# The schedule of the residual transposes into the DRAM accumulator, and the form of the shared-term accumulate DMA in the FFN down projection

A Trainium2 kernel in Tile, reviewed for correctness before it was run.

## The reference

~~~python
import math
import jax, jax.numpy as jnp
from jax import lax
import numpy as np
D_MODEL = 2048
BATCH = 1
SEQ = 512
DEPTH = 1
D_MIX = D_MODEL
D_A = D_MIX // 2
D_B = D_MIX - D_A
N_HEADS_A = 8
HD_A = D_A // N_HEADS_A
N_GROUPS_B = 8
CHUNK = 128
CONV_W = 3
EMB_DIM = 33
N_BANDS = (EMB_DIM - 1) // 2
FILTER_ORDER = 64
DECAY_TARGET = 1e-2
FAST_DECAY_PCT = 0.3
SLOW_DECAY_PCT = 1.5
D_FF = 5504
D_IN = 2 * D_A + 3 * D_B
EPS = 1e-6
kernel_name = "hybrid_sgu_hyena_convglu_encoder"
def rms_norm(x, g):
    xf = x.astype(jnp.float32)
    y = xf * lax.rsqrt(jnp.mean(xf * xf, axis=-1, keepdims=True) + EPS)
    return (y * g.astype(jnp.float32)).astype(x.dtype)
def dwconv3(x, w, b):
    xp = jnp.pad(x, ((0, 0), (1, 1), (0, 0)))
    return xp[:, :-2] * w[0] + xp[:, 1:-1] * w[1] + xp[:, 2:] * w[2] + b
def positional_features(L):
    t = jnp.linspace(0.0, 1.0, L, dtype=jnp.float32)[:, None]
    w = (2.0 * math.pi / L) * jnp.arange(L, dtype=jnp.float32)[:, None]
    f = jnp.linspace(1e-4, N_BANDS - 1, N_BANDS, dtype=jnp.float32)[None]
    z = jnp.concatenate([t, jnp.cos(f * w), -jnp.sin(f * w)], axis=-1)
    return z, t
def hyena_filter(L, w1, b1, w2, b2, w3, b3, freq, wout):
    f32 = jnp.float32
    z, t = positional_features(L)
    fr = freq.astype(f32)
    h = jnp.sin(fr * (z @ w1.astype(f32) + b1.astype(f32)))
    h = jnp.sin(fr * (h @ w2.astype(f32) + b2.astype(f32)))
    h = jnp.sin(fr * (h @ w3.astype(f32) + b3.astype(f32)))
    h = h @ wout.astype(f32)
    max_decay = math.log(DECAY_TARGET) / FAST_DECAY_PCT
    min_decay = math.log(DECAY_TARGET) / SLOW_DECAY_PCT
    deltas = jnp.abs(jnp.linspace(min_decay, max_decay, D_B, dtype=f32))
    window = jnp.exp(-t * jnp.concatenate([deltas, deltas])[None])
    h = h * window
    h_fwd, h_bwd = h[:, :D_B], h[:, D_B:]
    k = jnp.concatenate([h_fwd, jnp.zeros((1, D_B), f32), h_bwd[:0:-1]], axis=0)
    l1 = jnp.sum(jnp.abs(k), axis=0, keepdims=True)
    return k / (l1 + EPS)
def bidir_long_conv(v, k):
    L = v.shape[1]
    V = jnp.fft.rfft(v.astype(jnp.float32), n=2 * L, axis=1)
    K = jnp.fft.rfft(k, n=2 * L, axis=0)
    return jnp.fft.irfft(V * K[None], n=2 * L, axis=1)[:, :L]
def setup_inputs(seed: int = 0) -> dict:
    key = jax.random.key(seed)
    ks = jax.random.split(key, 32)
    def nrm(k, shape, scale):
        return jax.random.normal(k, shape, jnp.float32) * scale
    def gain(k, shape):
        return 1.0 + 0.02 * jax.random.normal(k, shape, jnp.float32)
    Dp = DEPTH
    return {
        "x": nrm(ks[0], (BATCH, SEQ, D_MODEL), 1.0),
        "norm1_g": gain(ks[1], (Dp, D_MODEL)),
        "w_in": nrm(ks[2], (Dp, D_MODEL, D_IN), D_MODEL ** -0.5),
        "sgu_norm_g": gain(ks[3], (Dp, D_A)),
        "sgu_w": nrm(ks[4], (Dp, N_HEADS_A, CHUNK, CHUNK), CHUNK ** -0.5),
        "sgu_b": gain(ks[5], (Dp, N_HEADS_A, CHUNK)),
        "hy_conv_w": nrm(ks[6], (Dp, CONV_W, 3 * D_B), CONV_W ** -0.5),
        "hy_conv_b": nrm(ks[7], (Dp, 3 * D_B), 0.02),
        "hy_f_w1": nrm(ks[8], (Dp, EMB_DIM, FILTER_ORDER), EMB_DIM ** -0.5),
        "hy_f_b1": nrm(ks[9], (Dp, FILTER_ORDER), 0.1),
        "hy_f_w2": nrm(ks[10], (Dp, FILTER_ORDER, FILTER_ORDER), FILTER_ORDER ** -0.5),
        "hy_f_b2": nrm(ks[11], (Dp, FILTER_ORDER), 0.1),
        "hy_f_w3": nrm(ks[12], (Dp, FILTER_ORDER, FILTER_ORDER), FILTER_ORDER ** -0.5),
        "hy_f_b3": nrm(ks[13], (Dp, FILTER_ORDER), 0.1),
        "hy_f_freq": gain(ks[14], (Dp, FILTER_ORDER)),
        "hy_f_wout": nrm(ks[15], (Dp, FILTER_ORDER, 2 * D_B), FILTER_ORDER ** -0.5),
        "hy_d_skip": nrm(ks[16], (Dp, D_B), 1.0),
        "outnorm_a_g": gain(ks[17], (Dp, D_A)),
        "outnorm_b_g": gain(ks[18], (Dp, D_B)),
        "w_out": nrm(ks[19], (Dp, D_MIX, D_MODEL), D_MIX ** -0.5),
        "norm2_g": gain(ks[20], (Dp, D_MODEL)),
        "ffn_w_up": nrm(ks[21], (Dp, D_MODEL, 2 * D_FF), D_MODEL ** -0.5),
        "ffn_dw_w": nrm(ks[22], (Dp, CONV_W, D_FF), CONV_W ** -0.5),
        "ffn_dw_b": nrm(ks[23], (Dp, D_FF), 0.02),
        "ffn_w_down": nrm(ks[24], (Dp, D_FF, D_MODEL), D_FF ** -0.5),
        "final_g": gain(ks[25], (D_MODEL,)),
    }
def reference(x, norm1_g, w_in, sgu_norm_g, sgu_w, sgu_b, hy_conv_w, hy_conv_b,
              hy_f_w1, hy_f_b1, hy_f_w2, hy_f_b2, hy_f_w3, hy_f_b3, hy_f_freq,
              hy_f_wout, hy_d_skip, outnorm_a_g, outnorm_b_g, w_out, norm2_g,
              ffn_w_up, ffn_dw_w, ffn_dw_b, ffn_w_down, final_g):
    B, L, _ = x.shape
    n_chunks = L // CHUNK
    for l in range(DEPTH):
        h = rms_norm(x, norm1_g[l])
        p = h @ w_in[l]
        a_u = p[..., :D_A]
        a_v = p[..., D_A:2 * D_A]
        b_in = p[..., 2 * D_A:]
        zu = jax.nn.gelu(a_u, approximate=False)
        zv = rms_norm(jax.nn.gelu(a_v, approximate=False), sgu_norm_g[l])
        zv = zv.reshape(B, n_chunks, CHUNK, N_HEADS_A, HD_A)
        s = jnp.einsum('hij,bcjhd->bcihd', sgu_w[l], zv)
        s = s + sgu_b[l].T[None, None, :, :, None]
        y_a = zu * s.reshape(B, L, D_A)
        b_c = dwconv3(b_in, hy_conv_w[l], hy_conv_b[l])
        bx0 = b_c[..., :D_B]
        bx1 = b_c[..., D_B:2 * D_B]
        bv = b_c[..., 2 * D_B:]
        k = hyena_filter(L, hy_f_w1[l], hy_f_b1[l], hy_f_w2[l], hy_f_b2[l],
                         hy_f_w3[l], hy_f_b3[l], hy_f_freq[l], hy_f_wout[l])
        u = bv * bx1
        yc = bidir_long_conv(u, k).astype(x.dtype) + u * hy_d_skip[l]
        y_b = bx0 * yc
        merged = jnp.concatenate([rms_norm(y_a, outnorm_a_g[l]),
                                  rms_norm(y_b, outnorm_b_g[l])], axis=-1)
        x = x + merged @ w_out[l]
        h = rms_norm(x, norm2_g[l])
        gv = h @ ffn_w_up[l]
        g = dwconv3(gv[..., :D_FF], ffn_dw_w[l], ffn_dw_b[l])
        val = gv[..., D_FF:]
        x = x + (jax.nn.gelu(g, approximate=False) * val) @ ffn_w_down[l]
    return rms_norm(x, final_g)
_first_inputs = setup_inputs
def setup_inputs(seed=0):
    import zlib
    import numpy as np
    out = dict(_first_inputs(seed))
    spreads = {}
    factors = {'sgu_norm_g': 7.714,
     'sgu_b': 7.231,
     'hy_conv_b': 2.989,
     'hy_f_b1': 7.845,
     'hy_f_b2': 7.543,
     'hy_f_b3': 5.288,
     'hy_f_freq': 8.0,
     'outnorm_a_g': 5.229,
     'outnorm_b_g': 5.114,
     'norm2_g': 4.725,
     'ffn_dw_b': 6.721,
     'final_g': 2.728}
    for name, (base, spread) in spreads.items():
        noise = np.random.default_rng([zlib.crc32(name.encode()), seed]).standard_normal(out[name].shape)
        drawn = base * np.exp(spread * noise) if base else spread * noise
        out[name] = __import__('jax').numpy.asarray(drawn.astype(out[name].dtype))
    for name, factor in factors.items():
        out[name] = (out[name] * factor).astype(out[name].dtype)
    return out
_narrow_inputs = setup_inputs
def setup_inputs(seed=0):
    out = dict(_narrow_inputs(seed))
    wider = {'sgu_norm_g': 4.72, 'sgu_b': 4.7, 'outnorm_a_g': 3.3, 'outnorm_b_g': 3.33, 'final_g': 3.07}
    for name, times in wider.items():
        mean = out[name].mean()
        out[name] = (mean + times * (out[name] - mean)).astype(out[name].dtype)
    return out
_drawn_inputs = setup_inputs
def setup_inputs(seed=0):
    import zlib
    import numpy as np
    out = dict(_drawn_inputs(seed))
    spreads = {}
    factors = {}
    for name, (base, spread) in spreads.items():
        noise = np.random.default_rng([zlib.crc32(name.encode()), seed]).standard_normal(out[name].shape)
        drawn = base * np.exp(spread * noise) if base else spread * noise
        out[name] = __import__('jax').numpy.asarray(drawn.astype(out[name].dtype))
    for name, factor in factors.items():
        out[name] = (out[name] * factor).astype(out[name].dtype)
    return out
~~~

## The kernel before

This version produced NaN or inf:

~~~text
NonfiniteError: xd_5607 has 32768 nan elements, 50%
~~~

Parts that the change does not touch are left out, as marked.

~~~python
import math
from contextlib import ExitStack
from itertools import chain
import numpy as np
import concourse.bass as bass
import concourse.tile as tile
from concourse import mybir
from concourse.masks import make_identity
from concourse._compat import with_exitstack
F32 = mybir.dt.float32
F32R = mybir.dt.float32r
AF = mybir.ActivationFunctionType
ALU = mybir.AluOpType
P = 128
D = 2048
L = 512
NT = L // P
KD = D // P
DA = 1024
CB = 1024
DFF = 5504
NFF = DFF // P
EMB = 33
FO = 64
EPS = 1e-6
NH = 8
CC = 256
NCC = CB // CC
QUARTER = {0: ("11", 0, 0), 1: ("12", 0, 1), 2: ("22", 1, 1), 4: ("21", 1, 0)}
SUMS = (
# ... lines 31 to 33 left out
KS = 8
TWO_PI = 2.0 * math.pi
# ... lines 36 to 38 left out
MAGIC = 1.5 * 2.0**23
PI_F = 3.1415925
@with_exitstack
def encoder_kernel(ctx: ExitStack, tc: tile.TileContext, a: dict, out: bass.AP):
    nc = tc.nc
    ACT, DVE, POOL, PE, SP = nc.scalar, nc.vector, nc.gpsimd, nc.tensor, nc.sync
    def f32(ap):
        return ap.bitcast(F32)
    def pool(name, side=None, space=None, stack=None):
# ... lines 48 to 52 left out
        return (stack or ctx).enter_context(tc.tile_pool(**kw))
    psum = pool("psum", space=bass.MemoryType.PSUM)
    def bank(name):
        return psum.tile([P, 512], F32, tag="mm", name=name, bufs=4)
    def sbank(name):
        return psum.tile([P, 512], F32, tag="sd", name=name, bufs=4)
# ... lines 59 to 69 left out
    for gi in range(len(groups)):
        for half, kind in enumerate(("gate", "value")):
            R = [("R", kind, gi, k0) for k0 in range(KS, KD, 2)]
            U = [("U", kind, gi, u) for u in range(7)]
            S = [("S", gi - 1, half, u) for u in (0, 1, 2, 3, 5, 4, 6)] if gi else []
# ... lines 75 to 78 left out
            for n, r in zip(((0, 2, 3, 2), (2, 2, 1, 2), (1, 2, 1, 3))[2 if half and gi == last else half], R):
                ffn_order += [r] + S[:n]
                S = S[n:]
# ... lines 82 to 101 left out
    def load_raw(key):
        src, k0, nk, c0, n = key
        raw = wp.tile([P, 2, 512], F32, tag="raw", name="raw", bufs=3)
# ... lines 105 to 158 left out
    def split_to(n):
        while st_["split"] < min(n, len(plan)):
# ... lines 161 to 166 left out
            else:
                nk, n_ = (2, 512) if plan[i][0] in ("S", "U") else (plan[i][2], plan[i][4])
                hi = wp.tile([P, 2, 512], F32R, tag="hi", name="hi", bufs=3)
                lo = wp.tile([P, 2, 512], F32R, tag="lo", name="lo", bufs=3)
# ... lines 171 to 197 left out
    def pad(name, nbytes, side=None, stack=None):
        pool(name, side=side, stack=stack).tile([P, nbytes // 4], F32, name=name)
# ... lines 200 to 202 left out
    hH = Apool.tile([P, KD, L], F32R, name="hH")
    hL = Apool.tile([P, KD, L], F32R, name="hL")
    xs = ExitStack()
    xpool = pool("x", side="right", stack=xs)
    NCOL = a["cols"].shape[1]
    cols1 = const.tile([P, KD + 4], F32, name="cols1")
    ACT.dma_start(cols1, a["cols"][:, : KD + 4])
    fcol = cols1[:, KD:]
    cols = const.tile([P, NCOL], F32, name="cols")
# ... lines 212 to 216 left out
    xq = [xpool.tile([P, 4, L], F32, tag="xq", name="xq", bufs=4) for _ in range(4)]
# ... lines 218 to 229 left out
    ident = const.tile([P, P], F32, name="ident")
    make_identity(nc, ident)
    ones = const.tile([P, P], F32, name="ones")
    DVE.memset(ones, 1.0)
    nhalf = const.tile([P, 1], F32, name="nhalf")
    DVE.memset(nhalf, -0.5)
    early = const.tile([P, 1], F32, name="early")
# ... lines 237 to 240 left out
    def yl(name, dt=F32):
        return ylp.tile([P, L], dt, tag="yl", name=name, bufs=8)
# ... lines 243 to 245 left out
    def rms_col(acc, n, name):
# ... lines 247 to 250 left out
        r = const.tile([P, NT], F32, tag="rc", name=name, bufs=3)
        rsqrt(r[:, :nt], o[:, :nt], n)
        return r
    def row_of(r, name, nt=NT):
# ... lines 255 to 257 left out
        row = const.tile([P, L], F32, tag="rb", name=name, bufs=2)
# ... lines 259 to 269 left out
    ss1 = const.tile([P, NT, 2], F32, name="ss1")
# ... lines 271 to 274 left out
    def load_xn(n):
        for i in range(len(xn), n):
            xn.append(xpool.tile([P, D // 2], F32, tag="xn", name="xn", bufs=2))
# ... lines 278 to 283 left out
    khat_d = dram.tile([NCC, P, 4 * 2 * CC], F32, name="khat_d")
    rl1 = const.tile([P, CB // P], F32, name="rl1")
    fs = ExitStack()
    fm = pool("mlp", stack=fs)
    zw = fm.tile([EMB, L + FO], F32, name="zw")
    ACT.dma_start(zw, a["zw"])
    zT, fw1 = zw[:, :L], zw[:, L:]
    fw2 = fm.tile([FO, 3 * FO], F32, name="fw2")
# ... lines 292 to 299 left out
    def mlp_sin(hp, i):
        n_ = hp.shape[0]
        s = fm.tile([P, L], F32, tag="s", name="s", bufs=1)[:n_, :]
        DVE.tensor_scalar(s, hp, fcol[:n_, i : i + 1], fcol[:n_, 3:4], ALU.add, ALU.mult)
        n = fm.tile([P, L], F32, tag="n", name="n", bufs=1)[:n_, :]
# ... lines 305 to 309 left out
        h = fm.tile([P, L], F32, tag="h", name="h", bufs=1)[:n_, :]
        ACT.activation(h, s, AF.Sin)
        hcur.append(h)
    h3 = fm.tile([P, L], F32R, name="h3")
    h0 = fm.tile([P, P], F32R, name="h0")
    def mlp_out():
        h = hcur[-1]
        t = fm.tile([P, L], F32R, name="h3t")
# ... lines 318 to 343 left out
    tabH = fm.tile([P, 4, 2, P], F32R, name="tabH")
    tabL = fm.tile([P, 4, 2, P], F32R, name="tabL")
    tab_pair = load_pair(tabH, tabL, fm.tile([P, 4, 2, P], F32, name="traw"), a["fwd"], SP)
    SP.dma_start(cols, a["cols"])
    def filter_pieces(tab):
        fp = fm
        def load(c):
            wr = fp.tile([P, 2, CC], F32, tag="wr", name="wr", bufs=2)
            ACT.dma_start(wr, a["wout"][:, :, c * CC : (c + 1) * CC])
            win = fp.tile([P, NT, CC], F32, tag="win", name="win", bufs=1)
            ACT.dma_start(win, a["win"][:, :, c * CC : (c + 1) * CC])
            return wr, win
        def split_w(wr):
            wH = fp.tile([P, 2, CC], F32R, tag="wH", name="wH", bufs=1)
            wL = fp.tile([P, 2, CC], F32R, tag="wL", name="wL", bufs=1)
# ... lines 359 to 374 left out
        for c in range(NCC):
            hh = []
            for d in range(2):
                h = fp.tile([P, NT, CC], F32, tag=f"h{d}", name=f"h{d}", bufs=1)
# ... lines 379 to 393 left out
            kout = fp.tile([P, 2, 2, 2, CC], F32, tag="kh", name="kh", bufs=1)
            U = fp.tile([P, 2, 2, CC], F32, tag="U", name="U", bufs=1)
            T = fp.tile([P, 2, 2, CC], F32, tag="T", name="T", bufs=1)
            def part(op):
                s = fp.tile([P, NT, CC], F32, tag="t", name="ksum", bufs=2)
                POOL.tensor_tensor(s, hh[0], hh[1], op)
                sH = fp.tile([P, NT, CC], F32R, tag="kH", name="kH", bufs=1)
                sL = fp.tile([P, NT, CC], F32R, tag="kL", name="kL", bufs=1)
                exact_pair(sH, sL, s)
                return sH, sL
            def combine(cs, b):
                od = fp.tile([P, 512], F32, tag="od", name="od", bufs=1)
# ... lines 406 to 433 left out
            for d in range(2):
                m = fp.tile([P, NT, CC], F32, tag="t", name="mag", bufs=2)
# ... lines 436 to 438 left out
            od = fp.tile([P, 512], F32, tag="od", name="od", bufs=1)
# ... lines 440 to 449 left out
            ab = fp.tile([P, CC], F32, tag="ab", name="ab", bufs=1)
# ... lines 451 to 477 left out
    def ut(name, dt=F32, shape=None):
        return yps[0].tile(shape or [P, L], dt, tag="u", name=name, bufs=8)
    def xt(name, dt=F32, shape=None):
        return yps[0].tile(shape or [P, L], dt, tag="xb", name=name, bufs=8)
    gv = [[None] * 2 for _ in range(NT)]
    ssv = const.tile([P, NT, 2], F32, name="ssv")
    def projB(g):
        ps = [bank("pv") for _ in range(NT)]
        for k0 in range(0, KD, 2):
            hi, lo = next_unit((w_in, k0, 2, DA + g * 512, 512))
            for kk in range(2):
# ... lines 489 to 492 left out
                if k == KD - 1:
# ... lines 494 to 496 left out
                    for t in range(NT):
                        sq = mp.tile([P, 512], F32, tag="t0", name="sq", bufs=3)
# ... lines 499 to 506 left out
    def conv3(pl, ps, r, names, fb, to=None):
        w0, w1, w2_, b = (lambda i, n=n: col(*n(fb + i)) for n in names)
        es = []
        for o in ps:
            e = pl.tile([P, L], F32, tag="ev", name="ev", bufs=4)
# ... lines 512 to 516 left out
        for f, e in enumerate(es):
            d = to(f) if to else pl.tile([P, L], F32, tag="cv", name="cv", bufs=2)
# ... lines 519 to 527 left out
    def passing(name):
        return lambda f: mp.tile([P, L], F32, tag="cv", name=name, bufs=2)
# ... lines 530 to 595 left out
    r1c = const.tile([P, NT], F32, tag="rc", name="r1c", bufs=3)
# ... lines 597 to 609 left out
    sb = mp.tile([P, NH, P], F32, name="sb")
# ... lines 611 to 613 left out
    w2 = mp.tile([P, NH, 2, P], F32R, name="w2")
    go_to(49)
    raw = wp.tile([P, NH, P], F32, tag="raw", name="raw", bufs=3)
# ... lines 617 to 622 left out
    def sgu_pieces():
        rv = const.tile([P, NT], F32, name="rv")
        DVE.tensor_tensor(rv, ssv[:, :, 0], ssv[:, :, 1], ALU.add)
        rsqrt(rv, rv, DA)
        acc_a = const.tile([P, L], F32, tag="acc", name="acc_a", bufs=1)
# ... lines 628 to 642 left out
        for h in range(NH):
# ... lines 644 to 655 left out
            st = mp.tile([P, NT, P], F32, tag="t0", name="st", bufs=3)
            for half in range(2):
                tl = mp.tile([P, 2, P], F32, tag="tl", name="tl", bufs=2)
# ... lines 659 to 664 left out
            sq = mp.tile([P, 512], F32, tag="t0", name="sq", bufs=3)
# ... lines 666 to 672 left out
        for h in range(NH):
            ya = mp.tile([P, L], F32, tag="t0", name="yan", bufs=3)
            DVE.tensor_tensor(ya, au[h], ra, ALU.mult)
            H = yp.tile([P, L], F32R, tag="yh", name="yh", bufs=8)
# ... lines 677 to 695 left out
    tabH = tabp.tile([P, 4, 2, P], F32R, name="tabH")
    tabL = tabp.tile([P, 4, 2, P], F32R, name="tabL")
    invH = tabp.tile([P, 8, CC], F32R, name="invH")
    invL = tabp.tile([P, 8, CC], F32R, name="invL")
# ... lines 700 to 704 left out
    ):
        split = load_pair(H, Lo, wp.tile(list(H.shape), F32, tag="raw", name="raw", bufs=3), src)
# ... lines 707 to 715 left out
    xas = [kp.tile([P, 4, L], F32, tag=f"xa{i}", name=f"xa{i}", bufs=1) for i in range(2)]
    xbs = [kp.tile([P, 2, L], F32, tag="xb", name="xb", bufs=4) for i in range(4)]
# ... lines 718 to 737 left out
    def quad(tag):
        return dp.tile([P, 2, 2, CC], F32, tag=tag, name=tag, bufs=1)
    def flat(ap):
        return ap.rearrange("p m c -> p (m c)")
    def spl(name):
        return dp.tile([P, 4, CC], F32R, tag="spl", name=name, bufs=4)
    yb = {}
    acc_b = const.tile([P, L], F32, tag="acc", name="acc_b", bufs=1)
    conv = {}
    def load_kh(c):
        kh = dp.tile([P, 2, 2, 2 * CC], F32, tag="kh", name="kh", bufs=1)
# ... lines 749 to 762 left out
    def products(c):
        bs = conv[c].pop("b")
        G = dp.tile([P, 2, 2, 2, CC], F32, tag="G", name="G", bufs=1)
        U, T = quad("U"), quad("T")
# ... lines 767 to 786 left out
    def spectra(c, par):
        G, U, T = conv[c]["Y"]
# ... lines 789 to 856 left out
    def h2_tiles(pl, q):
        return pl.tile([P, 4, L], F32R, name=f"h2H{q}"), pl.tile([P, 4, L], F32R, name=f"h2L{q}")
    h2 = []
    def done_b(q, ps):
        ts_ = []
        for f, o in enumerate(ps):
            t = bo.tile([P, L], F32, tag="ev", name="tb", bufs=4)
# ... lines 864 to 870 left out
    def load_res():
        q = len(res)
        t = bo.tile([P, 4, L], F32, tag="res", name="res", bufs=1)
# ... lines 874 to 904 left out
    def hc_tiles(pl, i):
        return tuple(pl.tile([P, 7, 2, 256], F32R, name=f"hc{n}{i}") for n in "HL")
    def squares(q, new):
        if not ss2s:
            ss2s.append(const.tile([P, L], F32, tag="acc", name="ss2", bufs=1))
# ... lines 910 to 928 left out
    go_to(2)
    inverse(NCC - 1, 0)
    go_to(3)
    inverse(NCC - 1, 1)
    finish(NCC - 1)
    ds_.close()
    ts_k.close()
    bo = pool("bo", stack=left)
    a2s = ExitStack()
    A2 = pool("A2", side="right", stack=a2s)
    hc.append(hc_tiles(A2, 0))
    hq0 = A2.tile([P, 4, L], F32, tag="q2", name="hq0", bufs=1)
    load_res()
    go_to(5)
    rbc.append(rms_col(acc_b, 1024, "rbc"))
    go_to(7)
    rbs.append(row_of(rbc[0], "rbb"))
    def new_ev():
        return bo.tile([P, L], F32, tag="ev", name="sq2", bufs=4)
    go_to(10)
    load_res()
    for n, step in enumerate(norm2(0, hq0, by_two(new_ev()), new_ev)):
        step()
        go_to(11 + n)
    h2.extend((None, None, (A2.tile([P, 4, L], F32R, tag="q2", name="h2H2", bufs=1), A2.tile([P, 4, L], F32R, name="h2L2"))))
    go_to(18)
    load_res()
    squares(1, new_ev)
    go_to(26)
    load_res()
    for step in norm2(2, None, None, new_ev):
        step()
    go_to(32)
    left.close()
    A3 = pool("A3", side="right", stack=a2s)
    h2.append(h2_tiles(A3, 3))
    hc.append(hc_tiles(A3, 1))
    fst = ExitStack()
    ff = pool("ffn", stack=fst)
    fw = (lambda i: ("fw", i), lambda i: ("fw", NFF + i), lambda i: ("fw", 2 * NFF + i), lambda i: ("fb", i))
    r2, sets = [], {}
    xd = dram.tile([4, NT, P, 512], F32, name="xd")
    shared = dram.tile([2, 2, P, 512], F32, name="shared")
    special["raw"] = lambda: kp.tile([P, 2, 512], F32, tag="xb", name="sraw", bufs=4)
    posts, later, pieces = [], [], []
    def flush():
        while posts:
            posts.pop(0)()
        posts.extend(later)
        later.clear()
    def piece():
        if pieces:
            pieces.pop(0)()
    def hk(k):
        H, Lo = h2[k // 4]
        return H[:, k % 4, :], Lo[:, k % 4, :]
    def turn_x(k):
        o = sbank("xt")
        q, x_ = k // 4, xa(k)
        for t in range(NT):
            PE.transpose(o[:, t * P : (t + 1) * P], x_[:, t * P : (t + 1) * P], ident)
        if k % 3:
            ACT.copy(x_, o)
        else:
            DVE.tensor_copy(x_, o)
        w = xas[q] if k < 8 else xbs[k // 2 - 4]
        n = w.shape[1]
        if k % n == n - 1:
            k0 = k % 4 - (n - 1)
            for t in range(NT):
                SP.dma_start(
                    xd[q, t].rearrange("p (k c) -> p k c", k=4)[:, k0 : k0 + n], w[:, :, t * P : (t + 1) * P]
                )
    ps_of, begun = {}, set()
    gg, sums = {}, {}
    tmp = []
    def conv_pieces(gi):
        j0, nf = groups[gi]
        g = gg[gi]
        def times(f):
            DVE.tensor_tensor(g[:, f, :], g[:, f, :], r2[0], ALU.mult)
        def conv(f):
            w0, w1, w2_, b = (col(*n(j0 + f)) for n in fw)
            e, d = g[:, f, :], tmp[f % 2]
            ACT.activation(d, e, AF.Identity, bias=b, scale=w1)
            if f + 1 < nf:
                times(f + 1)
            DVE.scalar_tensor_tensor(d[:, 1:L], e[:, : L - 1], w0, d[:, 1:L], ALU.mult, ALU.add)
            DVE.scalar_tensor_tensor(d[:, : L - 1], e[:, 1:L], w2_, d[:, : L - 1], ALU.mult, ALU.add)
            ACT.activation(e, d, AF.Gelu)
            POOL.tensor_tensor(e, e, r2[0], ALU.mult)
        def start():
            times(0)
            conv(0)
        return [start] + [lambda f=f: conv(f) for f in range(1, nf)]
    def gate_out(gi):
        gg[gi] = kp.tile([P, 4, L], F32, tag="xa0", name="gg", bufs=1)
        sm = sums.pop(("gate", gi))
        for f, o in enumerate(ps_of.pop(("gate", gi))):
            DVE.tensor_tensor(gg[gi][:, f, :], sm[:, f, :], o, ALU.add)
        pieces.extend(conv_pieces(gi))
    def value_out(gi):
        while pieces:
            piece()
        g, sm = gg[gi], sums.pop(("value", gi))
        for f, o in enumerate(ps_of.pop(("value", gi))):
            DVE.tensor_tensor(sm[:, f, :], sm[:, f, :], o, ALU.add)
        nf = groups[gi][1]
        for f in range(0, nf, 2):
            fs_ = slice(f, min(f + 2, nf))
            later.append(lambda fs_=fs_: DVE.tensor_tensor(g[:, fs_, :], g[:, fs_, :], sm[:, fs_, :], ALU.mult))
        if gi < last:
            H = ff.tile([P, 7, 2, 256], F32R, tag="aH", name="aH", bufs=1)
            Lo = ff.tile([P, 7, 2, 256], F32R, tag="aL", name="aL", bufs=1)
            sets[gi] = (H, Lo)
            pieces.extend(seven(gg.pop(gi), H, Lo, by_two(tmp[0])))
    def banks_of(kind, gi):
        if (kind, gi) not in ps_of:
            ps_of[kind, gi] = [bank("pa") for _ in range(groups[gi][1])]
        return ps_of[kind, gi]
    def fresh(*bank_):
        new = bank_ not in begun
        begun.add(bank_)
        return new
    def outlet(kind, gi, done):
        if done:
            posts.append(lambda: (gate_out if kind == "gate" else value_out)(gi))
    def regular(e, hook=None):
        _, kind, gi, k0 = e
        j0, nf = groups[gi]
        hi, lo = next_unit((w_up, k0, 2, (0 if kind == "gate" else DFF) + j0 * P, nf * P), flush)
        ps = banks_of(kind, gi)
        end = gi > 0 or kind == "value"
        for kk in range(2):
            k = k0 + kk
            for f in range(nf):
                fs_ = slice(f * P, (f + 1) * P)
                bh, bl = hk(k)
                mm3(ps[f], hi[:, kk, fs_], lo[:, kk, fs_], bh, bl, fresh(kind, gi, f), end and k == KD - 1, True)
            if hook:
                hook(k)
        outlet(kind, gi, end and k0 == KD - 2)
    def upper(e):
        _, kind, gi, u = e
        nf = groups[gi][1]
        hi, lo = (by_four(w) for w in next_unit(e, flush))
        ps = banks_of(kind, gi)
        if u == 0:
            sums[kind, gi] = kp.tile([P, 4, L], F32, tag="xa1", name="sums", bufs=1)
        sm = sums[kind, gi]
        n2 = nf - 2
        first, second = slice(0, 256), slice(256, 512)
        if u in (0, 1):
            chains[kind, "ab"[u]] = by_two(sbank("u" + "ab"[u]))
        for f in range(2):
            if f >= n2 and u in (1, 2, 5):
                continue
            if u in (0, 3, 5, 1):
                o, new = chains[kind, "b" if u == 1 else "a"][:, f, :], u < 2 and f == 0
            else:
                f_ = f + 2 * (u == 2)
                o, new = ps[f_][:, (first, second)[u == 6]], fresh(kind, gi, f_)
            for j in range(4):
                cs = slice(f * P, (f + 1) * P)
                H, Lo = hc[j // 2]
                end = j == 3
                mm3(o, hi[:, j, cs], lo[:, j, cs], H[:, u, j % 2, :], Lo[:, u, j % 2, :], new and j == 0, end, True)
        def out_0():
            ACT.copy(sm[:, :2, first], chains[kind, "a"])
        def out_3():
            x_ = sm[:, 2:nf, first]
            ACT.copy(x_, chains[kind, "a"][:, :n2])
            DVE.tensor_tensor(x_, x_, chains[kind, "b"][:, :n2], ALU.add)
        def out_5():
            ACT.copy(sm[:, :2, second], chains[kind, "a"])
            DVE.tensor_tensor(sm[:, 2:nf, second], sm[:, :n2, second], chains[kind, "b"][:, :n2], ALU.add)
        if u in (0, 3, 5):
            posts.append((out_0, out_3, out_5)[(0, 3, 5).index(u)])
        outlet(kind, gi, gi == 0 and kind == "gate" and u == 6)
    chains = {}
    CHAIN = "aeeagcc"
    OUTS = ((0, 0), (1, 1), (0, 1), None, (0, 0), (1, 1), (1, 0))
    def down_out(gi, dp, u):
        st = ff.tile([P, 2, 512], F32, tag="cs", name="cs", bufs=3)
        for tp in range(2):
            ACT.copy(st[:, tp, :], chains[dp, CHAIN[u]][tp])
        def quarter(th, dh):
            return xd[dp + 2 * dh, 2 * th : 2 * th + 2]
        if u != 3:
            POOL.dma_start(quarter(*OUTS[u]).rearrange("t p c -> p t c"), st, accum_op=ALU.add)
            return
        sh = shared[dp].rearrange("t p c -> p t c")
        if gi == 0:
            SP.dma_start(sh, st)
        else:
            POOL.dma_start(sh, st, accum_op=ALU.add)
        if gi == last - 1:
            for th, dh in ((0, 1), (1, 0), (1, 1)):
                POOL.dma_start(
                    quarter(th, dh).rearrange("t p c -> (t p) c"), shared[dp].rearrange("t p c -> (t p) c"),
                    accum_op=ALU.add,
                )
    def strassen(e):
        _, gi, dp, u = e
        H, Lo = sets[gi]
        if u == 0:
            for c in "ea":
                chains[dp, c] = [sbank("s" + c) for _ in range(2)]
        elif u == 5:
            for c in "gc":
                chains[dp, c] = [sbank("s" + c) for _ in range(2)]
        hi, lo = next_unit(e, flush)
        for tp in range(2):
            ts_ = slice(tp * P, (tp + 1) * P)
            for k in range(2):
                mm3(
                    chains[dp, CHAIN[u]][tp], H[:, u, k, ts_], Lo[:, u, k, ts_], hi[:, k, :], lo[:, k, :],
                    k == 0 and u not in (2, 3, 6), k == 1, True,
                )
        posts.append(lambda: down_out(gi, dp, u))
    def new_sq():
        return ff.tile([P, L], F32, tag="aL", name="sq2", bufs=1)
    def first_hook(k):
        n = k - KS
        if n == 0:
            for step in norm2(3, None, None, new_sq):
                step()
            hq1 = ff.tile([P, 4, L], F32, tag="aH", name="hq1", bufs=1)
            rows.extend(norm2(1, hq1, ff.tile([P, 2, 256], F32, tag="cs", name="s1", bufs=3), new_sq)[:3])
        elif n < 4:
            rows.pop(0)()
        elif n == 4:
            rows.append(rms_col(ss2s[0], D, "r2c"))
        elif n == 6:
            r2.append(row_of(rows[0], "r2"))
            tmp.append(const.tile([P, L], F32, tag="acc", name="tmp0", bufs=1))
            tmp.append(const.tile([P, L], F32, tag="rb", name="tmp1", bufs=2))
        for j in (3 * n // 2, 3 * n // 2 + 1)[: 2 - n % 2]:
            turn_x(j + 8 if j < 8 else j - 4)
    rows = []
    units = iter(ffn_order)
    for e in units:
        if e[0] == "S":
            strassen(e)
        elif e[0] == "U":
            upper(e)
            if e[1:3] == ("gate", 0) and e[3] < 4:
                turn_x(e[3])
        else:
            regular(e, first_hook if e[1:3] == ("gate", 0) else None)
            if e[1] == "gate" and e[3] == KS:
                piece()
        if e[0] != "U":
            piece()
        if e == ("R", "value", last, KD - 2):
            break
    a2s.close()
    tail = ExitStack()
    lp_ = pool("last", side="right", stack=tail)
    j0, nf = groups[last]
    lH = lp_.tile([P, nf, D], F32R, name="lH")
    lL = lp_.tile([P, nf, D], F32R, name="lL")
    aH = lp_.tile([P, nf, L], F32R, name="laH")
    aL = lp_.tile([P, nf, L], F32R, name="laL")
    ssf = const.tile([P, NT, 4], F32, name="ssf")
    grow = lp_.tile([P, D], F32, name="grow")
    SP.dma_start(grow, a["final_g"].partition_broadcast(P))
    def last_pair(k0, q):
        nk = min(2, nf - k0)
        cs = slice(q * 512, (q + 1) * 512)
        return lH[:, k0 : k0 + nk, cs], lL[:, k0 : k0 + nk, cs], nk
    special["last"] = last_pair
    def last_operands():
        while pieces:
            piece()
        g = gg.pop(last)
        for f in range(nf):
            exact_pair(aH[:, f, :], aL[:, f, :], g[:, f, :])
    fin = {}
    def load_fin(t, q):
        if t not in fin:
            pl, tag = ((lp_, "fin0"), (lp_, "fin1"), (kp, "xa1"), (kp, "xa0"))[t]
            w = pl.tile([P, 4, L], F32, tag=tag, name="fin", bufs=1)
            fin[t] = [w[:, i, :] for i in range(4)]
        SP.dma_start(fin[t][q], xd[q, t])
    for e in units:
        if e[0] == "L":
            break
        strassen(e)
        if e == ("S", last - 1, 1, 4):
            last_operands()
    def last_out(t, q):
        o = ps_of.pop(("last", t, q))
        x_ = fin[t][q]
        DVE.tensor_tensor(x_, x_, o, ALU.add)
        ACT.activation(tmp[q % 2], x_, AF.Square, accum_out=ssf[:, t, q : q + 1])
        if (t, q) != (NT - 1, 3):
            DVE.tensor_tensor(x_, x_, grow[:, q * 512 : (q + 1) * 512], ALU.mult)
    def last_mm(t, q, k):
        if k == 0:
            ps_of["last", t, q] = (sbank if (q + t) % 2 else bank)("pl")
        cs = slice(q * 512, (q + 1) * 512)
        ts_ = slice(t * P, (t + 1) * P)
        mm3(ps_of["last", t, q], aH[:, k, ts_], aL[:, k, ts_], lH[:, k, cs], lL[:, k, cs], k == 0, k == nf - 1)
    def leave(t):
        r = const.tile([P, NT], F32, tag="rc", name="r3", bufs=3)
        DVE.tensor_reduce(r[:, 1:2], ssf[:, t, :], mybir.AxisListType.X, ALU.add)
        rsqrt(r[:, 0:1], r[:, 1:2], D)
        for q in range(4):
            x_ = fin[t][q]
            if q == 3 and t == NT - 1:
                DVE.scalar_tensor_tensor(x_, x_, r[:, 0:1], grow[:, 3 * 512 :], ALU.mult, ALU.mult)
            elif q == 1 or q == 2:
                ACT.activation(x_, x_, AF.Copy, scale=r[:, 0:1])
            else:
                DVE.tensor_scalar(x_, x_, r[:, 0:1], None, ALU.mult)
        for q in (0, 1, 3, 2):
            SP.dma_start(out[t * P : (t + 1) * P, q * 512 : (q + 1) * 512], fin[t][q])
    for q in (0, 2):
        for t in range(2):
            load_fin(t, q)
    for q in range(4):
        for k0 in range(0, nf, 2):
            next_unit(("L", k0, q), flush)
            for k in range(k0, min(k0 + 2, nf)):
                for t in range(2):
                    last_mm(t, q, k)
        for t, q_ in (((0, 1), (1, 1)), ((0, 3), (1, 3)), ((2, 0), (2, 2), (2, 1), (2, 3)), ((3, 0), (3, 2), (3, 1), (3, 3)))[q]:
            load_fin(t, q_)
        posts.extend(lambda t=t, q=q: last_out(t, q) for t in range(2))
    for t in range(2, NT):
        for q in range(4):
            for k in range(nf):
                last_mm(t, q, k)
            flush()
            if q < 2 and t == 2:
                leave(q)
            elif t == 3 and q == 1:
                leave(2)
            last_out(t, q)
    leave(3)
    tail.close()
    fst.close()
    keep.close()
def shape_constants():
    perm = np.concatenate([np.arange(r, L, 4) for r in range(4)])
    nb = (EMB - 1) // 2
    t = np.linspace(0.0, 1.0, L, dtype=np.float32)[:, None]
    w = (np.float32(2.0 * math.pi / L) * np.arange(L, dtype=np.float32))[:, None]
    f = np.linspace(1e-4, nb - 1, nb, dtype=np.float32)[None]
    fw = f * w
    z = np.concatenate([t, np.cos(fw), -np.sin(fw)], axis=-1).astype(np.float32)
    zT = np.ascontiguousarray(z[perm].T)
    lo, hi = math.log(1e-2) / 1.5, math.log(1e-2) / 0.3
    deltas = np.abs(np.linspace(lo, hi, CB, dtype=np.float32))
    win = np.exp(-t * deltas[None]).astype(np.float32)[perm]
    win = np.ascontiguousarray(win.reshape(NT, P, CB).transpose(1, 0, 2))
    i = np.arange(P)
    step = 2.0 * math.pi / 2048.0
    m, r, f = np.meshgrid(i, np.arange(4), i, indexing="ij")
    ang = ((2 * f + 1) * (4 * m + r)) % 2048 * step
    fwd = np.stack([np.cos(ang), np.sin(ang)], axis=2).astype(np.float32)
    f, e, kt, q, m = np.meshgrid(i, np.arange(2), np.arange(2), np.arange(2), i, indexing="ij")
    ang = (((2 * (f + 256 * kt) + 1) * (4 * m + 2 * q + e)) % 2048 * step).reshape(P, 2, 2, 256)
    inv = np.stack([np.cos(ang), np.sin(ang)], axis=2).astype(np.float32).reshape(P, 8, 256)
    return {"zT": zT, "win": win, "fwd": np.ascontiguousarray(fwd), "inv": np.ascontiguousarray(inv)}
_VECS = [
    ("norm1", "norm1_g"), ("norm2", "norm2_g"), ("sgu", "sgu_norm_g"), ("oa", "outnorm_a_g"),
    ("ob", "outnorm_b_g"), ("dskip", "hy_d_skip"), ("cb", "hy_conv_b"), ("cw", "hy_conv_w"),
    ("fb", "ffn_dw_b"), ("fw", "ffn_dw_w"), ("final", "final_g"),
]
_SIZES = {
    "norm1": D, "norm2": D, "sgu": DA, "oa": DA, "ob": CB, "dskip": CB, "cb": 3 * CB, "cw": 9 * CB,
    "fb": DFF, "fw": 3 * DFF, "final": D,
}
COLS = {}
_o = 0
for _n, _ in _VECS:
    COLS[_n] = (_o, _SIZES[_n] // P)
    _o += _SIZES[_n] // P + (4 if _n == "norm1" else 0)
_INS = [
    "w_in", "sgu_b", "w_out", "ffn_w_up", "ffn_w_down", "final_g",
]
def laid_out(inputs, zT):
    g = {n: np.ascontiguousarray(inputs[n]) for n in _INS}
    x = np.asarray(inputs["x"])[0]
    g["xN"] = np.ascontiguousarray(x.reshape(NT, P, D).transpose(1, 0, 2))
    g["xT"] = np.ascontiguousarray(x.T.reshape(KD, P, L).transpose(1, 0, 2))
    cols = [np.asarray(inputs[n]).reshape(-1, P).T for _, n in _VECS]
    mlp = [np.tile(np.asarray(inputs[n])[0], 2)[:, None] for n in ("hy_f_b1", "hy_f_b2", "hy_f_b3", "hy_f_freq")]
    g["cols"] = np.ascontiguousarray(np.concatenate(cols[:1] + mlp + cols[1:], axis=1))
    w = {n: np.asarray(inputs["hy_f_" + n])[0] for n in ("w1", "w2", "w3", "wout")}
    g["zw"] = np.ascontiguousarray(np.concatenate([zT, w["w1"]], axis=1))
    g["fw2"] = np.ascontiguousarray(np.concatenate([w["w2"], w["w3"], w["w3"]], axis=1))
    g["wout"] = np.ascontiguousarray(np.tile(w["wout"].reshape(FO, 2, CB), (2, 1, 1)))
    g["sguT"] = np.ascontiguousarray(np.asarray(inputs["sgu_w"])[0].transpose(2, 0, 1))
    return g
def kernel(**inputs):
    import concourse.bacc as _bacc
    from concourse.bass_utils import run_bass_kernel_spmd as _run
    nc = _bacc.Bacc("TRN2", target_bir_lowering=False, num_devices=1)
    arrays, aps = {}, {}
    tables = shape_constants()
    given = laid_out(inputs, tables.pop("zT"))
    given.update(tables)
    for name, v in given.items():
        arrays[f"in_{name}"] = v
        aps[name] = nc.dram_tensor(f"in_{name}", v.shape, mybir.dt.from_np(v.dtype), kind="ExternalInput").ap()
    out = nc.dram_tensor("out_0", (L, D), F32, kind="ExternalOutput").ap()
    with tile.TileContext(nc) as tc:
        encoder_kernel(tc, aps, out)
    r = _run(nc, [arrays], core_ids=[0])
    return r.results[0]["out_0"][None]
~~~

## The change

The residual stream lies feature-major in `xas` and `xbs` and must reach the DRAM tile `xd` token-major before the FFN down products are accumulated onto it. The twelve blocks handled beside the first gate matmuls are now spread over the eight hook calls by a `range` that alternates two and one blocks per call; the remaining four are turned beside the first upper products. The DRAM-to-DRAM accumulates that add the Strassen shared term to three quarters get `max_dma_last_dim=512`, so that each run stays one 512-element row.

~~~diff
--- before.py
+++ after.py
@@ -1125,9 +1125,9 @@
         if gi == last - 1:
             for th, dh in ((0, 1), (1, 0), (1, 1)):
                 POOL.dma_start(
                     quarter(th, dh).rearrange("t p c -> (t p) c"), shared[dp].rearrange("t p c -> (t p) c"),
-                    accum_op=ALU.add,
+                    accum_op=ALU.add, max_dma_last_dim=512,
                 )
     def strassen(e):
         _, gi, dp, u = e
         H, Lo = sets[gi]
@@ -1162,9 +1162,9 @@
         elif n == 6:
             r2.append(row_of(rows[0], "r2"))
             tmp.append(const.tile([P, L], F32, tag="acc", name="tmp0", bufs=1))
             tmp.append(const.tile([P, L], F32, tag="rb", name="tmp1", bufs=2))
-        for j in (3 * n // 2, 3 * n // 2 + 1)[: 2 - n % 2]:
+        for j in range((3 * n + 1) // 2, (3 * n + 4) // 2):
             turn_x(j + 8 if j < 8 else j - 4)
     rows = []
     units = iter(ffn_order)
     for e in units:
~~~

## The check

The check is the build for the chip, then a run in the instruction-level simulator with its race detector on. The run must end, and the outputs must be finite and agree with the reference within bounds. The ways it can end:

A. it passes
B. a data race: two accesses to the same memory (SBUF, PSUM or DRAM) that nothing orders, a PSUM bank conflict among them
C. a semaphore race: a wait that different increments can meet, or an increment or clear that is not ordered with a wait and can change what the wait sees
D. deadlock or hang: instructions wait on each other for ever, whether the build finds the cycle, the simulator stops, or the run times out
E. NaN or inf turns up in an output or on the way
F. wrong values: finite, but they differ from the reference by more than the check allows
G. a read of memory that was never written or still holds another tile's data, or an access out of bounds
H. the build refuses the kernel: no space, an operand or instruction that the hardware rules do not allow, or a check of the builder such as low-precision accumulation
I. the chip stops the program with an error

## The review, before the run

**Hook schedule.** `regular` calls `hook(k)` for k = 8..15, so n = 0..7.
- The old slice gave j = 0,1 | 1 | 3,4 | 4 | 6,7 | 7 | 9,10 | 10. Blocks 2, 5, 8 and 11 were missing, which are k = 10, 13, 4 and 7.
- Without k = 13 the DMA of `xbs[2]` never ran. Half of every `xd[3, t]` stayed unwritten: 32768 of 65536 elements, exactly the reported 50%. Without k = 7, all of `xd[1]` was unwritten.
- The new `range((3 * n + 1) // 2, (3 * n + 4) // 2)` gives 0,1 | 2 | 3,4 | 5 | 6,7 | 8 | 9,10 | 11. Every j appears once, so k = 8..15 and then 4..7. `turn_x(e[3])` with `e[3] < 4` adds k = 0..3.

**Coverage of `xd`.** The DMA fires at `k % n == n - 1`.
- k = 9 and 11 write the two halves of `xd[2]`; k = 13 and 15 write those of `xd[3]`.
- k = 7 writes `xd[1]` and k = 3 writes `xd[0]`. `k0` comes to 0, 2, 0, 2, 0, 0.
- No block is now sent before its partner has been turned, and none is turned twice in place.

**Turning x before its last feature-major use.**
- `norm2(3, ...)` runs whole at n = 0; block 12 is turned at n = 2.
- The three steps of `norm2(1, ...)` are popped at n = 1..3; block 4 is first turned at n = 5.
- Groups 0 and 2 were normalised earlier. Tile orders each in-place copy after earlier reads.

**Slots reused.**
- `sums` takes tag `xa1` in the U phase. The last access to `xas[1]` is the DMA after k = 7 at n = 7, earlier in the code, so the slot waits for it without a cycle.
- `gg` takes `xa0` after u = 6; `xas[0]` is finished at u = 3.
- `sraw` reuses `xb`. The last `xbs` access moves from n = 5 to n = 4, which only helps.

**PSUM.** The hook still makes twelve `sbank("xt")` tiles, two or one per call as before, so bank pressure on the four `sd` slots is unchanged. In the U phase chains a and b hold two banks, leaving two for the turns.

**Accumulation order.** The xd writes are traced in gate 0, and the first `down_out` comes with group 1. `xd` and `shared` are pool tiles, so Tile adds the waits between overlapping accumulates. The Trainium skill's DMA: Bandwidth & Descriptors page makes these waits necessary, since unordered accumulates lose additions.

**Strassen bookkeeping.** Shared is P0+P3.
- (0,0) gets P0+P4 and (0,1) gets shared+P1+P2.
- (1,0) gets shared+P5+P6 and (1,1) gets shared+P1+P5, which is the Winograd form.
- `shared` is plainly written at `gi == 0`, accumulated later, and added out once at `last - 1`. Each chain copy is flushed by `next_unit` before the next matmul into that bank.

**The DMA argument.** Both sides are [256, 512] contiguous. A limit of 512 keeps 256 rows of 2 KiB, dividing evenly, with the same elements on both sides. It stays below the 2048-element CCE limit on the same skill page, which a merged run could exceed. The residual risk is whether `dma_start` accepts this keyword with `accum_op`.

**Tail.**
- `load_fin` reads `xd[q, t]`, now fully written.
- `last_out` for q = 3 of t = 0 and 1 is flushed before `leave(0)`; `leave(2)` follows all four outputs of t = 2.
- The (t = 3, q = 3) block skips the `grow` multiply in `last_out`, and `leave` applies it.

**Least trusted place.** The numerics of the tail and the whole FFN sum deserve the least trust, because the earlier run stopped on NaN before its output was compared. The new keyword comes next. Nothing in the visible code contradicts either.

Chances: A 75%, B 3%, C 1%, D 3%, E 3%, F 7%, G 2%, H 5%, I 1%.

Forecast: A

## The result

The version gave wrong values.

~~~text
output 0 (1, 512, 2048): relative error 9.345e-01 (under 2e-2 is asked for); farthest at (0, 332, 636): -11.881157875061035 for 4.307071685791016
~~~

## The repair

A later version passed the same check. Against the failing version:

~~~diff
--- before.py
+++ after.py
@@ -1031,23 +1031,23 @@
         while pieces:
             piece()
         g, sm = gg[gi], sums.pop(("value", gi))
         for f, o in enumerate(ps_of.pop(("value", gi))):
             DVE.tensor_tensor(sm[:, f, :], sm[:, f, :], o, ALU.add)
         nf = groups[gi][1]
         for f in range(0, nf, 2):
             fs_ = slice(f, min(f + 2, nf))
             later.append(lambda fs_=fs_: DVE.tensor_tensor(g[:, fs_, :], g[:, fs_, :], sm[:, fs_, :], ALU.mult))
-        if gi < last:
-            H = ff.tile([P, 7, 2, 256], F32R, tag="aH", name="aH", bufs=1)
-            Lo = ff.tile([P, 7, 2, 256], F32R, tag="aL", name="aL", bufs=1)
-            sets[gi] = (H, Lo)
-            pieces.extend(seven(gg.pop(gi), H, Lo, by_two(tmp[0])))
+    def operands(gi):
+        H = ff.tile([P, 7, 2, 256], F32R, tag="aH", name="aH", bufs=1)
+        Lo = ff.tile([P, 7, 2, 256], F32R, tag="aL", name="aL", bufs=1)
+        sets[gi] = (H, Lo)
+        return seven(gg.pop(gi), H, Lo, by_two(tmp[0]))
     def banks_of(kind, gi):
         if (kind, gi) not in ps_of:
             ps_of[kind, gi] = [bank("pa") for _ in range(groups[gi][1])]
         return ps_of[kind, gi]
     def fresh(*bank_):
         new = bank_ not in begun
         begun.add(bank_)
         return new
     def outlet(kind, gi, done):
@@ -1067,45 +1067,45 @@
                 mm3(ps[f], hi[:, kk, fs_], lo[:, kk, fs_], bh, bl, fresh(kind, gi, f), end and k == KD - 1, True)
             if hook:
                 hook(k)
         outlet(kind, gi, end and k0 == KD - 2)
     def upper(e):
         _, kind, gi, u = e
         nf = groups[gi][1]
         hi, lo = (by_four(w) for w in next_unit(e, flush))
         ps = banks_of(kind, gi)
-        if u == 0:
-            sums[kind, gi] = kp.tile([P, 4, L], F32, tag="xa1", name="sums", bufs=1)
-        sm = sums[kind, gi]
         n2 = nf - 2
         first, second = slice(0, 256), slice(256, 512)
         if u in (0, 1):
             chains[kind, "ab"[u]] = by_two(sbank("u" + "ab"[u]))
         for f in range(2):
             if f >= n2 and u in (1, 2, 5):
                 continue
             if u in (0, 3, 5, 1):
                 o, new = chains[kind, "b" if u == 1 else "a"][:, f, :], u < 2 and f == 0
             else:
                 f_ = f + 2 * (u == 2)
                 o, new = ps[f_][:, (first, second)[u == 6]], fresh(kind, gi, f_)
             for j in range(4):
                 cs = slice(f * P, (f + 1) * P)
                 H, Lo = hc[j // 2]
                 end = j == 3
                 mm3(o, hi[:, j, cs], lo[:, j, cs], H[:, u, j % 2, :], Lo[:, u, j % 2, :], new and j == 0, end, True)
         def out_0():
+            sm = sums[kind, gi] = kp.tile([P, 4, L], F32, tag="xa1", name="sums", bufs=1)
             ACT.copy(sm[:, :2, first], chains[kind, "a"])
         def out_3():
+            sm = sums[kind, gi]
             x_ = sm[:, 2:nf, first]
             ACT.copy(x_, chains[kind, "a"][:, :n2])
             DVE.tensor_tensor(x_, x_, chains[kind, "b"][:, :n2], ALU.add)
         def out_5():
+            sm = sums[kind, gi]
             ACT.copy(sm[:, :2, second], chains[kind, "a"])
             DVE.tensor_tensor(sm[:, 2:nf, second], sm[:, :n2, second], chains[kind, "b"][:, :n2], ALU.add)
         if u in (0, 3, 5):
             posts.append((out_0, out_3, out_5)[(0, 3, 5).index(u)])
         outlet(kind, gi, gi == 0 and kind == "gate" and u == 6)
     chains = {}
     CHAIN = "aeeagcc"
     OUTS = ((0, 0), (1, 1), (0, 1), None, (0, 0), (1, 1), (1, 0))
     def down_out(gi, dp, u):
@@ -1124,26 +1124,26 @@
             POOL.dma_start(sh, st, accum_op=ALU.add)
         if gi == last - 1:
             for th, dh in ((0, 1), (1, 0), (1, 1)):
                 POOL.dma_start(
                     quarter(th, dh).rearrange("t p c -> (t p) c"), shared[dp].rearrange("t p c -> (t p) c"),
                     accum_op=ALU.add, max_dma_last_dim=512,
                 )
     def strassen(e):
         _, gi, dp, u = e
+        hi, lo = next_unit(e, flush)
         H, Lo = sets[gi]
         if u == 0:
             for c in "ea":
                 chains[dp, c] = [sbank("s" + c) for _ in range(2)]
         elif u == 5:
             for c in "gc":
                 chains[dp, c] = [sbank("s" + c) for _ in range(2)]
-        hi, lo = next_unit(e, flush)
         for tp in range(2):
             ts_ = slice(tp * P, (tp + 1) * P)
             for k in range(2):
                 mm3(
                     chains[dp, CHAIN[u]][tp], H[:, u, k, ts_], Lo[:, u, k, ts_], hi[:, k, :], lo[:, k, :],
                     k == 0 and u not in (2, 3, 6), k == 1, True,
                 )
         posts.append(lambda: down_out(gi, dp, u))
     def new_sq():
@@ -1170,19 +1170,20 @@
     for e in units:
         if e[0] == "S":
             strassen(e)
         elif e[0] == "U":
             upper(e)
             if e[1:3] == ("gate", 0) and e[3] < 4:
                 turn_x(e[3])
         else:
             regular(e, first_hook if e[1:3] == ("gate", 0) else None)
-            if e[1] == "gate" and e[3] == KS:
+            if e[1] == "gate" and e[3] == KS and e[2]:
+                pieces.extend(operands(e[2] - 1))
                 piece()
         if e[0] != "U":
             piece()
         if e == ("R", "value", last, KD - 2):
             break
     a2s.close()
     tail = ExitStack()
     lp_ = pool("last", side="right", stack=tail)
     j0, nf = groups[last]
~~~

## Which parts matter

Each of these was run through the same check:

- only the part of the repair at lines 1097 to 1099 (from `ACT.copy(sm[:, :2, first], chains[kind, "a"])`) of the failing version: gave wrong values, as before
- only the part of the repair at lines 1103 to 1103 (from `ACT.copy(sm[:, :2, second], chains[kind, "a"])`) of the failing version: gave wrong values, as before
- only the part of the repair at lines 1133 to 1133 (from `H, Lo = sets[gi]`) of the failing version: was refused by the build ("AssertionError: (144, ('S', 0, 0, 0), ('S', 0, 0, 1)) /   line 1340, in kernel: encoder_kernel(tc, aps, out) /   line 1173, in encoder_kernel: strassen(e)")
- the repair without its part at lines 1076 to 1078 (from `if u == 0:`) of the failing version: passed the check

## Why

The fault is older than the change. `value_out` queues the readers of `g` so that the first of them runs before the multiplications that finish `g`.

`value_out(gi)` does not multiply gate by value at once. It appends `DVE.tensor_tensor(g[:, fs_, :], g[:, fs_, :], sm[:, fs_, :], ALU.mult)` to `later`. `flush` empties `posts` first and only then does `posts.extend(later)`, so the multiplications wait for the next flush. In the same call `value_out` does `pieces.extend(seven(gg.pop(gi), H, Lo, by_two(tmp[0])))`, and those pieces can run as soon as the main loop reaches `if e[0] != "U":` / `piece()`.

The visible order lines give the trip. For `half` 1 of a group `gi` with `0 < gi < last`, the counts are `(2, 2, 1, 2)` and the S order is 0, 1, 2, 3, 5, 4, 6. After `("R", "value", gi, 14)` come S units 4 and 6 of group `gi - 1`:

1. R 14 posts `value_out(gi)`.
2. S 4 flushes it. The multiplications move to `posts` and the pieces of `seven` are queued.
3. After S 4 the main loop calls `piece()`. The first piece reads `g`, which is still GELU(conv) times `r2`, without the value factor.
4. S 6 flushes the multiplications. Later pieces run after the multiplications.

At least the first piece of the Strassen operands is thus built from the unfinished `g` in each such group and feeds `down_out`. The numbers are finite. Tile sees a read and then a write of `g` in that order and keeps them so, which leaves the race detector nothing to report. The outcome is the relative error of 9.345e-01.

Group 0 escapes if its value half is followed by the U units of group 1, after which no piece runs. The lines that place U are left out, but `end = gi > 0 or kind == "value"` fits U before R there.

The change itself did its work: the NaN in `xd` is gone. The earlier NaN stop hid this fault.

The repair moves the tiles and `seven` into `operands(gi)`. The main loop calls it after the first R unit of the next gate, where `e[3] == KS and e[2]`. By then the multiplications have been flushed, by S 6 or, for group 0 on the reading above, by the U units, so `seven` starts from a finished `g`. That is a cure by order; no check is silenced.

What the part runs decide:
- The later allocation of `sums` in `out_0` with the lookup in `out_3`, alone, gave wrong values as before.
- The lookup in `out_5` alone gave wrong values as before.
- The repair without removing the early `sums` allocation passed, so that removal is not needed.
- The part at `H, Lo = sets[gi]` alone was refused by an assertion that prints `('S', 0, 0, 0)` and `('S', 0, 0, 1)`. It adds a second `next_unit` while the old one stays, so it most likely takes two plan entries for one unit. It says nothing on the values.

Not settled: no run has the `operands` move alone, or the repair without the moved `next_unit`. The move also delays the new `aH` and `aL` tiles until S 6 of the old group has read its operands. Tile's release after all accessors should already protect those reads, but no run separates this. The bodies of `seven` and `next_unit` are left out, so which operand the first piece fills, and that `next_unit` flushes once per unit, are inferred.

## On a chip

It would do the same harm on a chip: the instruction order itself reads `g` before the multiplication, and the generated waits keep that order. The output would be finite and wrong with no error. This rests on the code; no run on a chip is shown.

## The review in hindsight

The review ended its search with "Nothing in the visible code contradicts either." It had named "the whole FFN sum" as a doubtful place, yet it never followed `value_out`, `later`, `flush` and `piece()`. It left this path of unchanged lines unexamined, although it noted itself that "the earlier run stopped on NaN before its output was compared".

The section "Strassen bookkeeping" checked the seven products and the flush of chain copies, but took the operands `sets[gi]` as given. Asking who writes `g` last and who reads it first would have shown the fault. `later` needs two flushes, while `pieces` needs one flush and one non-U unit. Writing out the two S units after `("R", "value", gi, 14)` puts a `piece()` between those flushes.

The code held a contrast: `last_operands` for the last group runs only after the second S unit following its last R unit, by which time the multiplications have been flushed.

The review was right that the new `range` covers all blocks. The DMA keyword, which it had left as a residual risk, was accepted: the kernel built, and the run ended with finite output.

## What to carry to other kernels

Where a kernel defers work through several queues, write out for each buffer the unit at which its last write and its first read are emitted, for every group and not only the first. Tile orders accesses as the code emits them, so a reader emitted too early can give finite wrong values with nothing for a race check to report. When the previous version stopped at a NaN, everything behind it is untested and needs the same tracing as the changed lines.
